# A change to a kernel

A Trainium2 kernel in raw Bass. Each change is traced through the code before it is run; then its result is given, and at the end why.

## The inputs

From the reference program:

~~~python
D_MODEL = 1024
BATCH = 1
SEQ = 256
DEPTH = 2
BLOCK = 128
EPS = 1e-6
ROPE_BASE = 10000.0
MLA_HEADS = 8
MLA_NOPE = 64
MLA_ROPE = 32
MLA_V = 64
MLA_Q_RANK = 384
MLA_KV_RANK = 256
SB_HEADS = 8
SB_DIM = 64
RET_HEADS = 8
RET_DK = 64
RET_DV = 64
BRANCH_WIDTH = 512
N_BRANCH = 3
D_FF = 4 * D_MODEL
IN_SIZES = (MLA_Q_RANK, MLA_KV_RANK, MLA_ROPE,
            SB_HEADS * SB_DIM, SB_HEADS * SB_DIM, SB_HEADS * SB_DIM,
            RET_HEADS * RET_DK, RET_HEADS * RET_DK, RET_HEADS * RET_DV, RET_HEADS * RET_DV,
            N_BRANCH * D_MODEL)
D_IN = sum(IN_SIZES)
HEAD_DIM = 64
GROUP_W = D_MODEL // 4
MIX_W = 4 * GROUP_W
DIFF_HEADS = GROUP_W // HEAD_DIM
DIFF_QK_DIM = HEAD_DIM // 2
CONV_W = GROUP_W
CONV_KERNEL = 31
GMLP_HEADS = GROUP_W // HEAD_DIM
GMLP_W = GROUP_W
CHUNK = 128
FOX_HEADS = GROUP_W // HEAD_DIM
FOX_W = GROUP_W
D_FF_2 = ((8 * D_MODEL // 3 + 127) // 128) * 128
Q_BLOCK = 128
N_MOD = 9
NEG_INF = -1e30
DIFF_Q0 = 0
GMLP0 = CONV0 + 2 * CONV_W
def setup_inputs(seed=0):
    out = dict(first_inputs(seed))
    for name, value in second_inputs(seed + 1).items():
        if name != "x":
            out[name + "_2"] = value
    return out
def setup_inputs(seed=0):
    import zlib
    import numpy as np
    out = dict(_drawn_inputs(seed))
    spreads = {}
    factors = {'mla_q_norm_g': 8.0,
     'mla_kv_norm_g': 8.0,
     'ret_norm_g': 7.299,
     'final_norm_g': 2.767,
     'diff_qk_g_2': 8.0,
     'diff_lambda_2': 8.0,
     'diff_out_g_2': 7.388,
     'conv_b_2': 8.0,
     'conv_norm_g_2': 7.107,
     'conv_norm_b_2': 35.542,
     'gmlp_norm_g_2': 8.0,
     'gmlp_norm_b_2': 40.193,
     'gmlp_bs_2': 3.734,
     'fox_qk_g_2': 8.0,
     'fox_fb_2': 33.44}
    for name, (base, spread) in spreads.items():
        noise = np.random.default_rng([zlib.crc32(name.encode()), seed]).standard_normal(out[name].shape)
        drawn = base * np.exp(spread * noise) if base else spread * noise
        out[name] = __import__('jax').numpy.asarray(drawn.astype(out[name].dtype))
    for name, factor in factors.items():
        out[name] = (out[name] * factor).astype(out[name].dtype)
    return out
~~~

## The kernel

This version passes the check below. Parts that the changes do not touch are left out, as marked.

~~~python
import math
import numpy as np
import concourse.bass as bass
from concourse import mybir
F32 = mybir.dt.float32
F32R = mybir.dt.float32r
I32 = mybir.dt.int32
ACT = mybir.ActivationFunctionType
ALU = mybir.AluOpType
AX = mybir.AxisListType
P = 128
T = 256
D = 1024
KT = D // P
# ... lines 15 to 21 stand in the diff
FF_TILES = 16
FF2_TILES = 11
MOD = 9 * D // P
ADA_Q = 4
ADA_W = 9 * D // ADA_Q
MLA_SCALE = 96 ** -0.5
SB_SCALE = 64 ** -0.5
CHUNKS1 = (
    [("cq01", "r"), ("cq2kv0", "r"), ("kv1pe", "r"), ("rq0", "r"), ("rq1", "r"), ("rk0", "r"), ("rk1", "r"),
     ("bq0", "r"), ("bq1", "r"), ("bk0", "r"), ("bk1", "r"), ("uq0", "p"), ("uq1", "p"), ("ukv", "p"),
     ("bv0", "r"), ("bv1", "r"), ("rv0", "r"), ("rv1", "r"), ("rg0", "r"), ("rg1", "r")]
    + [(f"g{j}", "r") for j in range(12)]
    + [(f"br{n}{h}", "p") for n in (1, 0, 2) for h in range(2)]
    + [(f"wo{j}", "r") for j in range(4)]
    + [("up0", "r")] + [c for j in range(1, FF_TILES) for c in ((f"up{j}", "r"), (f"dn{j - 1}", "r"))]
    + [(f"dn{FF_TILES - 1}", "r")]
)
def ffn_chunks(n):
    out = [(f"fg{n}_0", "r"), (f"fu{n}_0", "r")]
    for j in range(1, FF2_TILES):
        out += [(f"fg{n}_{j}", "r"), (f"fu{n}_{j}", "r"), (f"fd{n}_{j - 1}", "r")]
    return out + [(f"fd{n}_{FF2_TILES - 1}", "r")]
# ... lines 44 to 61 left out
for _j in range(FF_TILES):
    GROUPS1 = GROUPS1 + [(f"up{_j}", "A")]
# ... lines 64 to 66 left out
def ffn_groups(n):
    return [(f"{s}{n}_{j}", "V") for j in range(FF2_TILES) for s in ("fg", "fu")]
# ... lines 69 to 78 left out
LAST_USE.update({f"br{n}{h}": f"b{n}_{2 * h + 1}" for n in range(3) for h in range(2)})
class Plan:
    def __init__(self, chunks, groups, x_before=0):
        self.chunks = chunks
        self.index = {n: i for i, (n, _) in enumerate(chunks)}
        self.kind = dict(chunks)
        self.uses = [len(range(s, len(chunks), RAW)) for s in range(RAW)]
        self.split = [n for n, k in chunks if k == "r"]
        self.split_index = {n: i for i, n in enumerate(self.split)}
        self.split_at = {}
        for i, name in enumerate(self.split):
            if i < 2:
                continue
            event = before = self.split[i - 2]
            for p, k in chunks:
                if k == "p" and self.index[before] < self.index[p] <= self.index[name] - RAW:
                    event = LAST_USE[p]
            self.split_at.setdefault(event, []).append(i)
        self.groups = [n for n, _ in groups]
# ... lines 98 to 122 left out
SIGNALS = (
# ... lines 124 to 126 left out
    "fox_cum", "fox_l", "fox_lf", "gelu_act", "gelu_vec", "gv_ready", "hH_ready", "h_ready", "high_a", "high_b",
# ... lines 128 to 130 left out
    "pad_zero", "pv_done", "rg_exp", "rope_ready", "rstd_ready", "sb_l", "sb_ln", "sb_summed", "sb_w", "sb_z",
# ... lines 132 to 134 left out
class Machine:
    def __init__(self, nc):
# ... lines 137 to 139 left out
        self.raw = sb("raw_weights", RAW * CH)
        self.wH = sb("weights_high", 2 * CH, F32R)
        self.wL = sb("weights_low", 2 * CH, F32R)
        self.x = sb("x", KT * T)
        self.hH = sb("h_high", KT * T, F32R)
        self.hL = sb("h_low", KT * T, F32R)
# ... lines 146 to 148 left out
        self.work = sb("work", 18432)
# ... lines 150 to 162 left out
        self.raw_full = [nc.alloc_semaphore(f"raw_full{s}") for s in range(RAW)]
        self.raw_done = [nc.alloc_semaphore(f"raw_done{s}") for s in range(RAW)]
# ... lines 165 to 181 left out
    def __getitem__(self, name):
        return self.named[name]
    def raw_slot(self, plan, name):
        s = plan.index[name] % RAW
        return self.raw[:, s * CH:(s + 1) * CH]
    def halves(self, plan, name):
        b = plan.split_index[name] % 2
        return self.wH[:, b * CH:(b + 1) * CH], self.wL[:, b * CH:(b + 1) * CH]
    def bank(self, plan, name):
        return self.ps[plan.group[name] % 4]
    def const(self, name):
        at, w = CONST[name]
        return self.consts[:, at:at + w]
    def turn(self, plan, name, l):
        s, k = plan.index[name] % RAW, plan.index[name] // RAW
        before = LAYERS * PLAN1.uses[s] if plan is PLAN2 else 0
        return s, l * plan.uses[s] + (before + k + 1)
    def wait_raw(self, eng, plan, name, l):
        s, n = self.turn(plan, name, l)
        eng.wait_ge(self.raw_full[s], n * 16)
# ... lines 202 to 207 stand in the diff
    def wait_freed(self, eng, plan, name):
        e, n = plan.freed[name]
        eng.wait_ge(self.freed[e], n)
    def wait_consumed(self, eng, plan, name):
        if name in plan.group:
            self.wait_full(eng, plan, name)
        else:
            downs = [n for n in plan.split if n not in plan.group]
            eng.wait_ge(self["down_used"], downs.index(name) + 1)
def split_high(act, m, plan, l, i):
    name = plan.split[i]
    raw, (high, _) = m.raw_slot(plan, name), m.halves(plan, name)
    m.wait_raw(act, plan, name, l)
    if i >= 2:
# ... lines 222 to 239 stand in the diff
class Steps:
    def __init__(self, eng, sem):
        self.eng, self.sem, self.n = eng, sem, 0
    def __call__(self, ins):
        self.n += 1
        ins.then_inc(self.sem, 1)
        self.eng.wait_ge(self.sem, self.n)
def sq_tiles(m):
    return m.scratch[:, 0:KT * T]
def h_temp(m):
    return m.work[:, 15360:15360 + KT * T]
def rms(m):
    return m.rs[:, 0:T]
def softplus(act, m, step, to, z):
    step(act.activation(to, z, ACT.Abs))
    step(act.activation(to, to, ACT.Exp, scale=-1.0))
    act.activation(to, to, ACT.Ln, bias=1.0).then_inc(m["softplus_done"], 1)
def log_sigmoid(dve, m, to, z, n):
    dve.wait_ge(m["softplus_done"], n)
    return dve.scalar_tensor_tensor(to, z, 0.0, to, ALU.min, ALU.subtract)
# ... lines 260 to 281 left out
def norm_vector(dve, m, k, gain, shift):
# ... lines 283 to 287 left out
    def low(j):
        dve.wait_ge(m["ht_ready"], 8 * k + 2 * j + 2)
        dve.wait_ge(m["hH_ready"], 8 * k + 2 * j + 2)
        if shift is None:
            c = slice(2 * j * T, (2 * j + 2) * T)
            dve.tensor_tensor(m.hL[:, c], h_temp(m)[:, c], m.hH[:, c].bitcast(F32), ALU.subtract).then_inc(m["h_ready"], 2)
        else:
            for t in (2 * j, 2 * j + 1):
                c = slice(t * T, (t + 1) * T)
                dve.scalar_tensor_tensor(m.hL[:, c], h_temp(m)[:, c], shift(t), m.hH[:, c].bitcast(F32), ALU.add,
                                         ALU.subtract).then_inc(m["h_ready"], 1)
    temp(0)
    for j in range(4):
        if j < 3:
            temp(j + 1)
        low(j)
def pe_begin(pe, m, plan, name):
    g = plan.group[name]
    if g >= 4:
        m.wait_freed(pe, plan, plan.groups[g - 4])
def pe_norm(pe, m, plan, k, name):
    pe_begin(pe, m, plan, name)
    for kt in range(KT):
        if kt % 2 == 0:
            pe.wait_ge(m["sq_ready"], 4 * k + kt // 2 + 1)
        mm = pe.matmul(m.bank(plan, name)[:, 0:T], m.const("ones"), sq_tiles(m)[:, kt * T:(kt + 1) * T],
                       start=(kt == 0), stop=(kt == KT - 1))
    mm.then_inc(m.bank_full[plan.group[name] % 4], 1)
def three(pe, out, aH, aL, bH, bL, start, stop):
    pe.matmul(out, aH, bH, start=start, stop=False, skip_group_check=True)
    pe.matmul(out, aH, bL, start=False, stop=False, skip_group_check=True)
    return pe.matmul(out, aL, bH, start=False, stop=stop, skip_group_check=True)
# ... lines 320 to 329 stand in the diff
        t = slice(kt * T, (kt + 1) * T)
        mm = three(pe, out, wH[:, c], wL[:, c], m.hH[:, t], m.hL[:, t], kt == 0, kt == KT - 1)
    if ft == 1:
        mm.then_inc(m.bank_full[plan.group[name] % 4], 1)
def pe_pair(pe, m, plan, l, name, h_wait=None):
    pe_tile(pe, m, plan, l, name, 0, h_wait)
# ... lines 336 to 345 stand in the diff
                       kt == 0, kt == KT - 1)
    mm.then_inc(m.bank_full[plan.group[name] % 4], 1)
def pe_down(pe, m, plan, l, name, j, steps, count):
    m.wait_split(pe, plan, name, l)
    pe.wait_ge(m["uL_ready"], count)
    wH, wL = m.halves(plan, name)
    for ft in range(KT):
        out = m.ps[4 + ft // 2][:, (ft % 2) * T:(ft % 2 + 1) * T]
        for kt in range(2):
            c = slice(kt * D + ft * P, kt * D + ft * P + P)
            u = slice((j % 2) * 512 + kt * T, (j % 2) * 512 + kt * T + T)
            mm = three(pe, out, wH[:, c], wL[:, c], m.uH[:, u], m.uL[:, u],
                       j == 0 and kt == 0 and ft % 2 == 0, j == steps - 1 and kt == 1)
    mm.then_inc(m["down_used"], 1)
def hidden_high(act, m, j, count):
    if count > 2:
        act.wait_ge(m["down_used"], count - 2)
    c = slice((j % 2) * 512, (j % 2) * 512 + 512)
    act.activation(m.uH[:, c], hidden(m, j), ACT.Copy).then_inc(m["uH_ready"], 1)
def hidden_low(dve, m, j, count):
    dve.wait_ge(m["uH_ready"], count)
    c = slice((j % 2) * 512, (j % 2) * 512 + 512)
    dve.tensor_tensor(m.uL[:, c], hidden(m, j), m.uH[:, c].bitcast(F32), ALU.subtract).then_inc(m["uL_ready"], 1)
def hidden(m, j):
    return m.work[:, 9216 + (j % 2) * 512:9216 + (j % 2) * 512 + 512]
def engine_layer_end(eng, m, n):
    eng.drain().then_inc(m.layer_end, 1)
    eng.wait_ge(m.layer_start, n + 1)
# ... lines 374 to 494 left out
def pe_layer1(pe, m, l):
    plan = PLAN1
# ... lines 497 to 520 left out
    for g in range(4):
# ... lines 522 to 525 left out
        w = m.raw_slot(plan, f"uq{g // 2}")
# ... lines 527 to 532 left out
    w = m.raw_slot(plan, "ukv")
# ... lines 534 to 544 left out
    for tt in range(2):
        name = f"kv{tt}"
        pe_begin(pe, m, plan, name)
        for kt in range(2):
            mm = pe.matmul(m.bank(plan, name)[:, :], latent_n(m, 3 + kt)[:, tt * P:(tt + 1) * P],
# ... lines 550 to 581 left out
    def branch(n, j):
        name, chunk = f"b{n}_{j}", f"br{n}{j // 2}"
# ... lines 584 to 586 left out
        w = m.raw_slot(plan, chunk)
# ... lines 588 to 611 left out
    for j in range(FF_TILES):
        pe_pair(pe, m, plan, l, f"up{j}", 1 if j == 0 else None)
        if j > 0:
            pe_down(pe, m, plan, l, f"dn{j - 1}", j - 1, FF_TILES, j)
        if j % 4 == 0 and j > 0:
            pe_mod(pe, m, plan, j // 4 - 1)
    pe_down(pe, m, plan, l, f"dn{FF_TILES - 1}", FF_TILES - 1, FF_TILES, FF_TILES)
    pe_mod(pe, m, plan, 3)
def pe_out(pe, m, plan, l, name, order):
    pe_begin(pe, m, plan, name)
    m.wait_split(pe, plan, name, l)
    wH, wL = m.halves(plan, name)
# ... lines 624 to 636 left out
def mix_low(dve, m, source, pair, n):
    dve.wait_ge(m["mix_high"], n + 1)
    c = slice(2 * pair * T, (2 * pair + 2) * T)
    dve.tensor_tensor(m.hL[:, c], source(m, 2 * pair, 2), m.hH[:, c].bitcast(F32), ALU.subtract).then_inc(m["mix_low"], 1)
# ... lines 641 to 648 left out
def act_layer1(act, m, l, ada):
    plan = PLAN1
    A = m.freed["A"]
    step = Steps(act, m["act_step"])
    def full(name):
        m.wait_full(act, plan, name)
        if name in plan.split_index:
            at_event(split_high, act, m, plan, l, name)
# ... lines 657 to 680 left out
    for g in range(4):
        name, chunk = f"uq{g}", plan.index[f"uq{g // 2}"]
        full(name)
        for i in range(2):
# ... lines 685 to 687 left out
            elif g % 2 == 1:
                ins.then_inc(m.raw_done[chunk % RAW], 2)
        at_event(split_high, act, m, plan, l, name)
    for name in ("kn3", "kv0", "kv1"):
        at_event(split_high, act, m, plan, l, name)
# ... lines 693 to 751 left out
    for name in ("b0_3", "b2_1"):
        m.wait_freed(act, plan, name)
        at_event(split_high, act, m, plan, l, name)
# ... lines 755 to 766 left out
    norm_high(act, m, 1, None)
    full("wo3")
    for j in range(FF_TILES):
        full(f"up{j}")
        if j >= 2:
            act.wait_ge(m["u_ready"], j - 1)
        act.activation(relu_temp(m, j), m.bank(plan, f"up{j}")[:, :], ACT.Relu).then_inc(A, 1)
        if j > 0:
            at_event(split_high, act, m, plan, l, f"dn{j - 1}")
        act.wait_ge(m["u_ready"], j + 1)
        hidden_high(act, m, j, j + 1)
        if j > 0:
            act.wait_ge(m["mac_done"], 2 * j)
        if j < FF_TILES - 1:
            ada_load(j + 1)
def vec_layer1(dve, m, l):
    plan = PLAN1
    V = m.freed["V"]
    step = Steps(dve, m["vec_step"])
    step(dve.tensor_copy(m.v1[:, :], m.vec1[:, bass.ds(l * NV1, NV1)]))
# ... lines 787 to 799 stand in the diff
    for t in range(5):
        g, r = (g1("cq", t), m.rs[:, 0:T]) if t < 3 else (g1("ckv", t - 3), m.rs[:, T:2 * T])
        dve.scalar_tensor_tensor(latent_n(m, t), latent(m, t), g, r, ALU.mult, ALU.mult).then_inc(m["cqn_ready"], 1)
    cos_m, sin_m = m.trig[:, 0:T], m.trig[:, T:2 * T]
    sin_r = m.trig[:, 3 * T:4 * T]
    for g in range(4):
        full(f"rsw{g}")
        t1 = rope_temp(m, g)
        dve.tensor_tensor(tiles(t1, 2), tiles(m.bank(plan, f"rsw{g}")[:, :], 2), wide(sin_r, 2), ALU.mult).then_inc(V, 1)
        m.wait_freed(dve, plan, f"rsw{g}")
        dve.wait_ge(m["cos_done"], g + 1)
        dve.tensor_tensor(ret_qk(m, 2 * g, 2), ret_qk(m, 2 * g, 2), t1, ALU.add).then_inc(m["rope_ready"], 1)
    full("psw")
    t1 = rope_temp(m, 4)
    dve.tensor_tensor(t1[:, 0:T], m.bank(plan, "psw")[:, 0:T], sin_m, ALU.mult).then_inc(V, 1)
    m.wait_freed(dve, plan, "psw")
    dve.wait_ge(m["cos_done"], 5)
    dve.tensor_tensor(tiles(mla_k(m, 0, HEADS)[64:96], HEADS), wide(latent(m, 5)[64:96], HEADS), wide(t1[64:96, 0:T], HEADS),
                      ALU.add).then_inc(m["key_rope_ready"], 1)
# ... lines 819 to 825 stand in the diff
    for tt in range(2):
        full(f"kv{tt}")
        for i in range(2):
            ins = dve.tensor_copy(mla_v(m)[:, tt * 512 + i * T:tt * 512 + (i + 1) * T],
                                  m.bank(plan, f"kv{tt}")[:, i * T:(i + 1) * T])
            if i == 1:
# ... lines 832 to 838 stand in the diff
        dve.tensor_tensor(tiles(t1, 2)[0:96], tiles(m.bank(plan, f"qsw{g}")[:, :], 2)[0:96], wide(sin_m[0:96], 2),
                          ALU.mult).then_inc(V, 1)
        m.wait_freed(dve, plan, f"qsw{g}")
        dve.wait_ge(m["cos_done"], 6 + g)
        dve.tensor_tensor(mla_q(m, 2 * g, 2)[0:96], mla_q(m, 2 * g, 2)[0:96], t1[0:96], ALU.add).then_inc(m["mla_rope_ready"], 1)
    for name in ("bv0", "bv1", "rv0", "rv1"):
        full(name)
    for g in range(2):
        full(f"rg{g}")
        log_sigmoid(dve, m, gates(m, 2 * g, 2), m.bank(plan, f"rg{g}")[:, :], g + 1).then_inc(m["rg_log"], 1)
    for g in range(2):
        dve.wait_ge(m["rg_exp"], g + 1)
        dve.tensor_tensor(ret_gate(m, 2 * g, 2), m.bank(plan, f"rg{g}")[:, :], gates(m, 2 * g, 2), ALU.mult).then_inc(V, 1)
    def log_weights(i):
        dve.wait_ge(m["sb_summed"], i - SB + 1)
        step(dve.tensor_tensor(z_buf(m, i), z_buf(m, i), m.ps[6][:, 0:384], ALU.add))
        dve.scalar_tensor_tensor(z_buf(m, i), z_buf(m, i), 0.0, m.const("neg_tr"), ALU.min, ALU.add).then_inc(m["sb_w"], 1)
    for s in range(TASKS + 2):
        if s < SB:
            dve.wait_ge(m["scored"], s + 1)
# ... lines 859 to 863 left out
        elif s < MLA:
# ... lines 865 to 872 left out
            step(dve.tensor_tensor(m_buf(m, s), m_buf(m, s), l_buf(m), ALU.subtract))
# ... lines 874 to 901 left out
    for g in range(2):
        full(f"ym{g}")
        c = branch_in(m, 8 + 2 * g, 2)
        dve.tensor_tensor(c, c, m.bank(plan, f"ym{g}")[:, :], ALU.subtract).then_inc(V, 1)
    def branch(n, j):
        name, chunk = f"b{n}_{j}", plan.index[f"br{n}{j // 2}"]
        m.wait_full(dve, plan, name)
        for i in range(2):
# ... lines 910 to 915 left out
            elif j % 2 == 1:
                ins.then_inc(m.raw_done[chunk % RAW], 2)
        if n != 1:
            add = dve.tensor_tensor(comb(m, 2 * j, 2), comb(m, 2 * j, 2), m.scratch[:, 2048 + (j % 2) * 512:2560 + (j % 2) * 512], ALU.add)
            if n == 2:
                add.then_inc(m["comb_ready"], 1)
            else:
                step(add)
    dve.wait_ge(m["gate_ready"], 12)
    for j in range(4):
        branch(1, j)
    for g in range(2):
        dve.wait_ge(m["yrstd_ready"], g + 1)
        for i in range(2):
            t = 2 * g + i
            r = m.scratch[:, 1024 + t * T:1024 + (t + 1) * T]
            step(dve.scalar_tensor_tensor(branch_in(m, 8 + t), branch_in(m, 8 + t), g1("ret", t), r, ALU.mult, ALU.mult))
        c = branch_in(m, 8 + 2 * g, 2)
        dve.tensor_tensor(c, c, ret_gate(m, 2 * g, 2), ALU.mult).then_inc(m["y_ready"], 1)
    for j in range(4):
        branch(0, j)
# ... lines 937 to 943 stand in the diff
        name = f"wo{j}"
        m.wait_full(dve, plan, name)
# ... lines 946 to 954 stand in the diff
            dve.wait_ge(m.ada_full[i % 4], l * 128 + (16 * (i // 4) + 16))
            ck = m.small[:, 32 + kt:33 + kt]
            if kt == 0:
                if q >= 2:
                    m.wait_full(dve, plan, f"ada{q - 2}")
                dve.tensor_scalar(ada_acc(m, q), ada_slot(m, i), ck, None, ALU.mult).then_inc(m["mac_done"], 1)
            else:
                dve.wait_ge(m["mac_done"], i)
                dve.scalar_tensor_tensor(ada_acc(m, q), ada_slot(m, i), ck, ada_acc(m, q), ALU.mult, ALU.add).then_inc(m["mac_done"], 1)
    def mods(q):
        name = f"ada{q}"
        m.wait_full(dve, plan, name)
        w = ADA_W // P
        b = m.vec2[:, bass.ds(l * NV2 + (VEC2["ada_b"][0] + q * w), w)]
        dve.tensor_tensor(m.mod[:, q * w:(q + 1) * w], m.bank(plan, name)[:, 0:w], b, ALU.add).then_inc(V, 1)
    for j in range(FF_TILES):
        m.wait_freed(dve, plan, f"up{j}")
        r = relu_temp(m, j)
# ... lines 973 to 981 stand in the diff
        hidden_low(dve, m, j, j + 1)
        macs(j)
        if j % 4 == 1 and j > 4:
            mods(j // 4 - 1)
    dve.wait_ge(m["down_used"], FF_TILES)
    for b in range(4):
        c = slice(b * 512, b * 512 + 512)
        dve.tensor_tensor(m.x[:, c], m.x[:, c], m.ps[4 + b][:, :], ALU.add).then_inc(m.x_ready, 1)
    mods(3)
    m.wait_freed(dve, plan, "ada3")
# ... lines 992 to 1002 stand in the diff
            c = tiles(ret_qk(m, 2 * g, 2), 2)
            pool.tensor_tensor(c, c, wide(cos_r, 2), ALU.mult).then_inc(m["cos_done"], 1)
        elif name == "psw":
            m.wait_full(pool, plan, name)
            pool.wait_ge(m["cqn_ready"], 5)
            pool.tensor_tensor(latent(m, 5), latent(m, 5), cos_m, ALU.mult).then_inc(m["cos_done"], 1)
        elif name.startswith("qsw"):
            g = int(name[3:])
# ... lines 1011 to 1018 stand in the diff
def diff_qk(m, t, n=1):
    return m.work[:, 1672 + t * T:1672 + (t + n) * T]
def diff_v(m):
    return m.work[:, 2696:3208]
PAD = 30
CW = T + PAD
POOL_TAPS = 8
def conv_in(m, t, tap):
    return m.work[:, 3208 + t * CW + tap:3208 + t * CW + tap + T]
def conv_acc(m, t, n=1):
    return m.work[:, 3780 + t * T:3780 + (t + n) * T]
def gmlp_u(m, t=0, n=2):
    return m.work[:, 4292 + t * T:4292 + (t + n) * T]
def gmlp_v(m):
    return m.work[:, 4804:5316]
def fox_qk(m, t, n=1):
    return m.work[:, 5316 + t * T:5316 + (t + n) * T]
def fox_v(m):
    return m.work[:, 6340:6852]
def mixed(m, t, n=1):
# ... lines 1039 to 1043 left out
def fox_spread(m, h, tt):
    return m.work[:, 11776 + (2 * h + tt) * P:11904 + (2 * h + tt) * P]
# ... lines 1046 to 1072 left out
def pe_layer2(pe, m, l):
    plan = PLAN2
    def done(name, mm):
        mm.then_inc(m.bank_full[plan.group[name] % 4], 1)
    def ffn(n, before, norm):
        for j in range(FF2_TILES):
            pe_pair(pe, m, plan, l, f"fg{n}_{j}", norm if j == 0 else None)
            pe_pair(pe, m, plan, l, f"fu{n}_{j}")
            if j > 0:
                pe_down(pe, m, plan, l, f"fd{n}_{j - 1}", j - 1, FF2_TILES, before + j)
        pe_down(pe, m, plan, l, f"fd{n}_{FF2_TILES - 1}", FF2_TILES - 1, FF2_TILES, before + FF2_TILES)
    def head_mean(name, mean, k):
        pe_begin(pe, m, plan, name)
        pe.wait_ge(m["z_sq"], k + 1)
        done(name, pe.matmul(m.bank(plan, name)[:, :], m.const(mean), head_sq(m, k), start=True, stop=True))
    def fill(name):
# ... lines 1089 to 1091 left out
        elif name in plan.split_index and name != "ff":
            pe_pair(pe, m, plan, l, name)
        elif name == "ff":
            pe_begin(pe, m, plan, name)
            m.wait_split(pe, plan, name, l)
            wH, wL = m.halves(plan, name)
            for tt in range(2):
                for kt in range(KT):
                    t = slice(kt * T + tt * P, kt * T + tt * P + P)
                    c = slice(kt * 256, kt * 256 + 4)
                    mm = three(pe, b[:, tt * 4:tt * 4 + 4], m.hH[:, t], m.hL[:, t], wH[:, c], wL[:, c], kt == 0, kt == KT - 1)
            done(name, mm)
# ... lines 1104 to 1107 left out
        elif name == "cum":
# ... lines 1109 to 1112 left out
            done(name, pe.matmul(b[:, 4:8], m.const("tri_le"), cols(m, FOX_LF + 4, 4), start=False, stop=True))
        elif name.startswith("cb"):
# ... lines 1115 to 1119 left out
            done(name, pe.matmul(b[:, 128:256], fox_spread(m, h, 1), m.const("tri_le"), start=False, stop=True))
        elif name in ("gs0", "gs1"):
# ... lines 1122 to 1130 left out
            done(name, mm)
        elif name == "cm":
# ... lines 1133 to 1136 left out
            done(name, mm)
        elif name == "cv":
# ... lines 1139 to 1142 left out
            done(name, mm)
        elif name == "do":
            pe_begin(pe, m, plan, name)
            pe.wait_ge(m["o_sq"], 2)
            done(name, pe.matmul(b[:, :], m.const("mean64"), head_sq(m, 0), start=True, stop=True))
# ... lines 1148 to 1161 left out
    def turn(f):
        if f > 0:
            pe.wait_ge(m["a_copied"], f)
        pe.wait_ge(m["p_ready"], f + 1)
        for b in range(3):
            mm = pe.transpose(m.ps[6][:, b * P:(b + 1) * P], z_buf(m, task_of(f))[:, b * P:(b + 1) * P], m.const("ident"))
        mm.then_inc(m["turned"], 1)
# ... lines 1169 to 1193 left out
    for s in range(TASKS2 + 2):
# ... lines 1195 to 1198 left out
        if finished(s - 1) is not None:
            turn(finished(s - 1))
# ... lines 1201 to 1207 left out
    ffn(2, FF2_TILES, 2)
def mod_col(m, k, t):
    return m.mod[:, 8 * k + t:8 * k + t + 1]
def act_layer2(act, m, l, row2):
    plan = PLAN2
# ... lines 1213 to 1215 left out
    def full(name):
        m.wait_full(act, plan, name)
        at_event(split_high, act, m, plan, l, name)
    def norm(k, name):
# ... lines 1220 to 1237 left out
        elif k == 1:
            at_event(split_high, act, m, plan, l, f"fd1_{FF2_TILES - 1}")
        else:
            full("mo3")
    def ffn(n, before):
        for j in range(FF2_TILES):
            name = f"fg{n}_{j}"
            full(name)
            if j >= 2:
                m.wait_freed(act, plan, f"fu{n}_{j - 2}")
# ... lines 1248 to 1251 left out
            full(f"fu{n}_{j}")
            m.wait_freed(act, plan, f"fu{n}_{j}")
            if j > 0:
                at_event(split_high, act, m, plan, l, f"fd{n}_{j - 1}")
# ... lines 1256 to 1276 left out
    def extras(s):
# ... lines 1278 to 1283 left out
        elif s == 4:
            at_event(split_high, act, m, plan, l, "ff")
# ... lines 1286 to 1367 left out
                               ACT.Square).then_inc(m["o_sq"], 1)
            to = mixed(m, pair if pair < 2 else 4 + pair)
            act.activation(to, m.ps[7][:, (pair % 2) * T:(pair % 2 + 1) * T], ACT.Copy).then_inc(m["y_copied"], 1)
        extras(s)
    act.wait_ge(m["y_copied"], 4)
    mix_high(act, m, mixed, MIX_ORDER[3])
    norm(2, "n3")
    ffn(2, FF2_TILES)
def vec_layer2(dve, m, l):
    plan = PLAN2
    V = m.freed["V"]
    step = Steps(dve, m["vec_step"])
    step(dve.tensor_copy(m.v2[:, :], m.vec2[:, bass.ds(l * NV2, NV2)]))
    step(dve.tensor_copy(m.mod[:, :], m.mods[:, bass.ds(l * MOD, MOD)]))
    def v2(name, t=0, n=1):
        at = VEC2[name][0] + t
        return m.v2[:, at:at + n]
    for k in range(3):
        dve.scalar_tensor_tensor(m.modx[:, 8 * k:8 * k + 8], m.mod[:, 24 * k + 8:24 * k + 16], 1.0, v2("norm", 8 * k, 8),
                                 ALU.add, ALU.mult)
# ... lines 1388 to 1397 stand in the diff
        for j in range(FF2_TILES):
            e, fg, fu = gate_temp(m, j), f"fg{n}_{j}", f"fu{n}_{j}"
            full(fg)
            log_sigmoid(dve, m, e, m.bank(plan, fg)[:, :], before + j + 1 + (SIGMOIDS2 if before else 0)).then_inc(m["fgate_log"], 1)
            dve.wait_ge(m["fgate_exp"], before + j + 1)
            dve.tensor_tensor(e, m.bank(plan, fg)[:, :], e, ALU.mult).then_inc(V, 1)
            m.wait_freed(dve, plan, fg)
            m.wait_full(dve, plan, fu)
# ... lines 1406 to 1414 stand in the diff
            hidden_low(dve, m, j, before + j + 1)
        dve.wait_ge(m["down_used"], before + FF2_TILES)
        at = 24 if n == 1 else 32
        for t in range(KT):
            c = slice(t * T, (t + 1) * T)
            ins = dve.scalar_tensor_tensor(m.x[:, c], m.ps[4 + t // 2][:, (t % 2) * T:(t % 2 + 1) * T], m.modx[:, at + t:at + t + 1],
                                           m.x[:, c], ALU.mult, ALU.add)
            if t % 2 == 1:
                ins.then_inc(m.x_ready, 1)
    def head_gain(k, qk, gain):
        dve.wait_ge(m["z_rstd"], k + 1)
        dve.scalar_tensor_tensor(qk, qk, gain, head_rs(m, k), ALU.mult, ALU.mult).then_inc(m["z_ready"], 1)
    def gelu_cube(k, z):
        t = gelu_temp(m)
        dve.wait_ge(m["gelu_act"], 2 * k + 1)
        step(dve.tensor_scalar(t, t, 0.044715 * GELU, GELU, ALU.mult, ALU.add))
        dve.tensor_tensor(t, t, z, ALU.mult).then_inc(m["gelu_vec"], 1)
    def gelu_log(k):
        dve.wait_ge(m["gelu_vec"], 3 * k + 1)
        log_sigmoid(dve, m, temp(m), gelu_temp(m), FF2_TILES + 2 + k).then_inc(m["gelu_vec"], 1)
# ... lines 1435 to 1448 left out
    def extras(s):
        if s == 1:
# ... lines 1451 to 1457 left out
            dve.wait_ge(m["pad_zero"], 1)
# ... lines 1459 to 1462 left out
        elif s == 4:
# ... lines 1464 to 1469 left out
            dve.scalar_tensor_tensor(cols(m, FOX_LF, 8), cols(m, FOX_Y, 8), 0.0, cols(m, FOX_L, 8), ALU.min,
                                     ALU.subtract).then_inc(m["fox_lf"], 1)
            dve.wait_ge(m["fox_lf"], 1)
            for h in range(4):
                for tt in range(2):
                    dve.tensor_scalar(fox_spread(m, h, tt), m.const("ones"), cols(m, FOX_LF + 4 * tt + h), None,
# ... lines 1476 to 1486 left out
        elif s == 7:
# ... lines 1488 to 1495 left out
            for tt in range(2):
                v = gmlp_v(m)[:, tt * T:(tt + 1) * T]
                step(dve.bn_stats(cols(m, STAT, 6), v))
                step(dve.bn_aggr(cols(m, STAT + 6, 2), cols(m, STAT, 6)))
                dve.tensor_copy(cols(m, STAT + 10 + tt), cols(m, STAT + 6))
                ins = dve.tensor_copy(cols(m, STAT + 12 + tt), cols(m, STAT + 7))
                ins.then_inc(m["ln_stat"], 1) if tt == 1 else step(ins)
            dve.wait_ge(m["ln_rstd"], 1)
            v = [gmlp_v(m)[:, tt * T:(tt + 1) * T] for tt in range(2)]
            for tt in range(2):
                ins = dve.tensor_scalar(v[tt], v[tt], cols(m, STAT + 10 + tt), cols(m, STAT + 16 + tt), ALU.subtract, ALU.mult)
# ... lines 1507 to 1525 left out
                step(dve.scalar_tensor_tensor(c, c, v2("cng", t), temp(m)[:, 0:T], ALU.mult, ALU.mult))
                dve.tensor_scalar(c, c, v2("cnb", t), None, ALU.add).then_inc(m["conv_normed"], 1)
            dve.wait_ge(m["conv_normed"], 2)
            gelu_mult(1, gmlp_u(m))
            m.wait_freed(dve, plan, "gs1")
            dve.tensor_tensor(mixed(m, 4, 2), mixed(m, 4, 2), gmlp_u(m), ALU.mult).then_inc(m["o_ready"], 2)
        elif s == 10:
            log_sigmoid(dve, m, conv_gate(m), conv_acc(m, 0, 2), FF2_TILES + 4).then_inc(m["conv_log"], 1)
        elif s == 11:
            dve.wait_ge(m["conv_exp"], 2)
            dve.tensor_tensor(mixed(m, 2, 2), conv_acc(m, 0, 2), conv_gate(m), ALU.mult).then_inc(m["o_ready"], 2)
            dve.wait_ge(m["z_rstd"], 5)
            dve.wait_ge(m["y_copied"], 2)
            o = mixed(m, 0, 2)
            dve.scalar_tensor_tensor(o, o, cols(m, 91), head_rs(m, 0), ALU.mult, ALU.mult).then_inc(m["o_ready"], 2)
        for n in {11: (0,), 13: (1, 2)}.get(s, ()):
            mix_low(dve, m, mixed, MIX_ORDER[n], n)
    def mask(h):
        m.wait_full(dve, plan, f"cb{h}")
        b, neg, to = m.bank(plan, f"cb{h}"), m.const("neg_nat"), fox_mask(m, h)
        dve.tensor_tensor(to[:, 0:128], neg[:, 0:128], b[:, 0:128], ALU.subtract)
# ... lines 1547 to 1556 stand in the diff
    step(dve.tensor_tensor(temp(m)[:, 32:64], lv[:, 64:96], lv[:, 96:128], ALU.mult))
    dve.tensor_reduce(m.small[:, 92:94], tiles(temp(m)[:, 0:64], 2), AX.X, ALU.add).then_inc(m["lam_sum"], 1)
    init = m.consts[:, bass.ds(l + CONST["lam_init"][0], 1)]
    step(dve.tensor_copy(m.small[:, 94:95], init))
    dve.wait_ge(m["lam_exp"], 1)
    step(dve.tensor_tensor(m.small[:, 95:96], m.small[:, 93:94], m.small[:, 92:93], ALU.subtract))
    step(dve.tensor_tensor(cols(m, LAM), m.small[:, 95:96], m.small[:, 94:95], ALU.subtract))
    step(dve.tensor_scalar(m.small[:, 95:96], m.small[:, 94:95], -1.0, 1.0, ALU.mult, ALU.add))
    step(dve.tensor_tensor(cols(m, 91), m.small[:, 95:96], v2("dout"), ALU.mult))
    step(dve.tensor_scalar(cols(m, 90), v2("fqk", 0), SB_SCALE, None, ALU.mult))
    for name in ("dq", "dk", "dv"):
        full(name)
    head_gain(0, diff_qk(m, 0, 2), v2("dqk", 0))
    head_gain(1, diff_qk(m, 2, 2), v2("dqk", 1))
    full("cg")
    log_sigmoid(dve, m, conv_gate(m), m.bank(plan, "cg")[:, :], FF2_TILES + 1).then_inc(V, 1)
    for s in range(TASKS2 + 2):
        k = 8 + 8 * (s % 2)
        z = z_buf(m, s)
        if s < TASKS2:
# ... lines 1577 to 1600 left out
            if s < FOX and s % 2 == 1:
                step(dve.tensor_scalar(m.small[:, k + 6:k + 8], m.small[:, k + 6:k + 8], cols(m, LAM), None, ALU.mult))
                z0 = z_buf(m, s - 1)
                step(dve.scalar_tensor_tensor(z[:, 0:128], z[:, 0:128], m.small[:, k + 6:k + 7], z0[:, 0:128], ALU.mult, ALU.add))
                dve.scalar_tensor_tensor(z[:, 128:384], z[:, 128:384], m.small[:, k + 7:k + 8], z0[:, 128:384], ALU.mult,
                                         ALU.add).then_inc(m["p_ready"], 1)
            else:
                step(dve.tensor_scalar(z[:, 0:128], z[:, 0:128], m.small[:, k + 6:k + 7], None, ALU.mult))
                last = dve.tensor_scalar(z[:, 128:384], z[:, 128:384], m.small[:, k + 7:k + 8], None, ALU.mult)
                last.then_inc(m["p_ready"], 1) if s >= FOX else step(last)
        extras(s)
        if s == 1:
            conv(1)
    mix_low(dve, m, mixed, MIX_ORDER[3], 3)
    for j in range(4):
        name = f"mo{j}"
        m.wait_full(dve, plan, name)
        for t in (2 * j, 2 * j + 1):
            c = slice(t * T, (t + 1) * T)
            ins = dve.scalar_tensor_tensor(m.x[:, c], m.bank(plan, name)[:, (t % 2) * T:(t % 2 + 1) * T], mod_col(m, 5, t), m.x[:, c],
# ... lines 1621 to 1634 stand in the diff
        for k in range(first, last):
            z = m.work[:, 3208 + k:3208 + k + 2 * CW].rearrange("p (t c) -> p t c", t=2)[:, :, 0:T]
            w = m.v2[:, at + k:at + k + 32:31].unsqueeze(2).to_broadcast([P, 2, T])
            if k == 0:
                step(pool.tensor_tensor(acc, z, w, ALU.mult))
            else:
# ... lines 1641 to 1658 stand in the diff
            pool.tensor_tensor(w, w, wide(m.const("tri_le"), 4), ALU.mult).then_inc(m["ws_ready"], 1)
            pool.memset(m.work[:, 3208:3208 + PAD], 0.0)
            pool.memset(m.work[:, 3208 + CW:3208 + CW + PAD], 0.0).then_inc(m["pad_zero"], 1)
TWO_PI = (6.28125, 0.0019350051879882812, 2 * math.pi - 6.28125 - 0.0019350051879882812)
ROUND = 12582912.0
def setup_positions(m):
    return m.work[:, 5 * T:6 * T].bitcast(I32)
def setup_condition(m, n=0):
    return m.work[:, 6 * T + 8 * n:6 * T + 8 * n + 8]
def vec_setup(dve, m):
    step = Steps(dve, m["vec_step"])
    step(dve.memset(m.small[:, 0:1], EPS))
    dve.wait_ge(m.loaded[0], 16)
    dve.wait_ge(m.loaded[1], 16)
    ang, n, pos = m.trig[:, :], m.work[:, 0:4 * T], m.work[:, 4 * T:5 * T]
    step(dve.tensor_copy(pos, setup_positions(m)))
    for k in range(2):
        ins = dve.tensor_scalar(tiles(ang[:, 2 * k * T:(2 * k + 2) * T], 2), wide(pos, 2), m.const("freq")[:, k:k + 1], None, ALU.mult)
    step(ins)
    for k in range(2):
# ... lines 1679 to 1681 left out
    step(dve.tensor_scalar(n, n, ROUND, None, ALU.subtract))
# ... lines 1683 to 1704 left out
def vec_final(dve, m):
    dve.wait_ge(m["rstd_ready"], 1)
    dve.wait_ge(m["sq_ready"], 4)
    for t in range(KT):
# ... lines 1709 to 1711 left out
def build(nc, x, pos, c, consts, vec1, vec2, row2, stream1, stream2, ada, out):
    m = Machine(nc)
    with nc.Block() as block:
        @block.sync
        def _(sp):
            for s in range(RAW):
                sp.sem_inc(m.raw_done[s], 2)
# ... lines 1719 to 1723 left out
            for plan, stream in ((PLAN1, stream1), (PLAN2, stream2)):
                n = len(plan.chunks)
                with sp.Fori(0, LAYERS) as l:
                    for i, (name, _) in enumerate(plan.chunks):
                        s, k = m.turn(plan, name, l)
                        sp.wait_ge(m.raw_done[s], k * 2)
                        sp.dma_start(m.raw[:, s * CH:(s + 1) * CH],
# ... lines 1731 to 1735 left out
        def _(act):
# ... lines 1737 to 1747 left out
        def _(dve):
# ... lines 1749 to 1759 left out
        def _(pool):
# ... lines 1761 to 1769 left out
        def _(pe):
# ... lines 1771 to 1823 left out
def first_chunk(name, a, l):
# ... lines 1825 to 1843 left out
    if key == "up":
        return packed(a["w_up"][l][:, n * 256:(n + 1) * 256], 8)
    if key == "dn":
        return packed(a["w_down"][l][n * 256:(n + 1) * 256], 2)
    return packed(w[:, at[key] + n * 256:at[key] + (n + 1) * 256], 8)
def second_chunk(name, a, l):
# ... lines 1850 to 1858 left out
    half = 256 * FF2_TILES
# ... lines 1860 to 1863 left out
def stream(plan, chunk, a):
    out = np.zeros((LAYERS * len(plan.chunks), P, CH), np.float32)
    for l in range(LAYERS):
        for i, (name, _) in enumerate(plan.chunks):
# ... lines 1868 to 1870 left out
def laid_out(a):
# ... lines 1872 to 1903 left out
    ada = a["ada_w_2"].reshape(LAYERS, KT, P, ADA_Q, ADA_W).transpose(0, 3, 1, 2, 4).reshape(LAYERS * 32, P, ADA_W)
    x = a["x"][0].T.reshape(KT, P, T).transpose(1, 0, 2).reshape(P, KT * T)
# ... lines 1906 to 1910 left out
def kernel(**inputs):
# ... lines 1912 to 1919 left out
    out = nc.dram_tensor("out_x", (P, KT * T), F32, kind="ExternalOutput").ap()
    build(nc, *args, out)
    got = run_bass_kernel_spmd(nc, [arrays], core_ids=[0]).results[0]["out_x"]
    return np.ascontiguousarray(got.reshape(P, KT, T).transpose(2, 1, 0).reshape(1, T, D))
~~~

## The check

Each version is built for the chip and then run in the instruction-level simulator with its race detector on. The run must end, and the outputs must be finite and agree with the reference within bounds. A version can fail by a data race, a semaphore race, a deadlock, NaN or inf, wrong values, a read of memory that it has not written, or a refusal by the build. The simulator fills memory that was never written with NaN and refuses most reads of bytes that still belong to an earlier tile.

## Change 1, to the kernel above

~~~diff
--- before.py
+++ after.py
@@ -15,7 +15,7 @@
 LAYERS = 2
 EPS = 1e-6
 CH = 2048
-SPLIT = 1280
+SPLIT = 1024
 RAW = 3
 BIG = -1.0e30
 HEADS = 8
@@ -202,6 +202,9 @@
     def wait_split(self, eng, plan, name, l):
         s, n = self.turn(plan, name, l)
         eng.wait_ge(self.raw_done[s], n * 2 + 2)
+    def wait_split_first(self, eng, plan, name, l):
+        s, n = self.turn(plan, name, l)
+        eng.wait_ge(self.raw_done[s], n * 2 + 1)
     def wait_full(self, eng, plan, name):
         g = plan.group[name]
         eng.wait_ge(self.bank_full[g % 4], g // 4 + 1)
@@ -222,18 +225,14 @@
         m.wait_consumed(act, plan, plan.split[i - 2])
     act.activation(high[:, 0:SPLIT], raw[:, 0:SPLIT], ACT.Copy).then_inc(m["high_a"], 1)
     act.activation(high[:, SPLIT:CH], raw[:, SPLIT:CH], ACT.Copy).then_inc(m["high_b"], 1)
-def split_low_pool(pool, m, plan, l, i):
+def split_low(dve, m, plan, l, i):
     name = plan.split[i]
     raw, (high, low) = m.raw_slot(plan, name), m.halves(plan, name)
-    pool.wait_ge(m["high_a"], i + 1)
-    pool.tensor_tensor(low[:, 0:SPLIT], raw[:, 0:SPLIT], high[:, 0:SPLIT].bitcast(F32),
-                       ALU.subtract).then_inc(m.raw_done[plan.index[name] % RAW], 1)
-def split_low_vector(dve, m, plan, l, i):
-    name = plan.split[i]
-    raw, (high, low) = m.raw_slot(plan, name), m.halves(plan, name)
+    done = m.raw_done[plan.index[name] % RAW]
+    dve.wait_ge(m["high_a"], i + 1)
+    dve.tensor_tensor(low[:, 0:SPLIT], raw[:, 0:SPLIT], high[:, 0:SPLIT].bitcast(F32), ALU.subtract).then_inc(done, 1)
     dve.wait_ge(m["high_b"], i + 1)
-    dve.tensor_tensor(low[:, SPLIT:CH], raw[:, SPLIT:CH], high[:, SPLIT:CH].bitcast(F32),
-                      ALU.subtract).then_inc(m.raw_done[plan.index[name] % RAW], 1)
+    dve.tensor_tensor(low[:, SPLIT:CH], raw[:, SPLIT:CH], high[:, SPLIT:CH].bitcast(F32), ALU.subtract).then_inc(done, 1)
 def at_event(split, eng, m, plan, l, name):
     for i in plan.split_at.get(name, ()):
         split(eng, m, plan, l, i)
@@ -320,10 +319,12 @@
 def pe_tile(pe, m, plan, l, name, ft, h_wait=None):
     if ft == 0:
         pe_begin(pe, m, plan, name)
-        m.wait_split(pe, plan, name, l)
+        m.wait_split_first(pe, plan, name, l)
     wH, wL = m.halves(plan, name)
     out = m.bank(plan, name)[:, ft * T:(ft + 1) * T]
     for kt in range(KT):
+        if ft == 0 and kt == KT // 2:
+            m.wait_split(pe, plan, name, l)
         if h_wait is not None and kt % 2 == 0 and ft == 0:
             pe.wait_ge(m["h_ready"], 8 * h_wait + kt + 2)
         c = slice(kt * 256 + ft * P, kt * 256 + ft * P + P)
@@ -336,10 +337,12 @@
     pe_tile(pe, m, plan, l, name, 1)
 def pe_tokens(pe, m, plan, l, name):
     pe_begin(pe, m, plan, name)
-    m.wait_split(pe, plan, name, l)
+    m.wait_split_first(pe, plan, name, l)
     wH, wL = m.halves(plan, name)
     for tt in range(2):
         for kt in range(KT):
+            if tt == 0 and kt == KT // 2:
+                m.wait_split(pe, plan, name, l)
             t = slice(kt * T + tt * P, kt * T + tt * P + P)
             c = slice(kt * 256, kt * 256 + 256)
             mm = three(pe, m.bank(plan, name)[:, tt * T:(tt + 1) * T], m.hH[:, t], m.hL[:, t], wH[:, c], wL[:, c],
@@ -787,13 +790,13 @@
     def g1(name, t=0):
         at = VEC1[name][0] + t
         return m.v1[:, at:at + 1]
-    split_low_vector(dve, m, plan, l, 0)
+    split_low(dve, m, plan, l, 0)
     norm_vector(dve, m, 0, lambda t: g1("mix", t), None)
-    split_low_vector(dve, m, plan, l, 1)
+    split_low(dve, m, plan, l, 1)
     def full(name):
         m.wait_full(dve, plan, name)
         if name in plan.split_index:
-            at_event(split_low_vector, dve, m, plan, l, name)
+            at_event(split_low, dve, m, plan, l, name)
     for name in ("cq01", "cq2kv0", "kv1pe", "rq0", "rq1", "rk0", "rk1"):
         full(name)
     dve.wait_ge(m["latent_rstd"], 1)
@@ -819,7 +822,7 @@
     for name in ("bq0", "bq1", "bk0", "bk1"):
         full(name)
     for name in ("uq1", "uq3"):
-        at_event(split_low_vector, dve, m, plan, l, name)
+        at_event(split_low, dve, m, plan, l, name)
     for g in range(4):
         full(f"kn{g}")
         dve.tensor_copy(mla_k(m, 2 * g, 2)[0:64], m.bank(plan, f"kn{g}")[0:64, :]).then_inc(V, 1)
@@ -832,7 +835,7 @@
                 ins.then_inc(V, 1)
             elif tt == 1:
                 ins.then_inc(m.raw_done[plan.index["ukv"] % RAW], 2)
-        at_event(split_low_vector, dve, m, plan, l, f"kv{tt}")
+        at_event(split_low, dve, m, plan, l, f"kv{tt}")
     for g in range(4):
         full(f"qsw{g}")
         t1 = rope_temp(m, g + 1)
@@ -937,7 +940,7 @@
     for j in range(4):
         branch(2, j)
     for n, name in enumerate(("b0_3", "b2_1")):
-        at_event(split_low_vector, dve, m, plan, l, name)
+        at_event(split_low, dve, m, plan, l, name)
     for j in range(4):
         mix_low(dve, m, comb, j, j)
     for j in range(4):
@@ -946,9 +949,9 @@
         c = slice(2 * j * T, (2 * j + 2) * T)
         dve.tensor_tensor(m.x[:, c], m.x[:, c], m.bank(plan, name)[:, :], ALU.add).then_inc(m.x_ready, 1)
         if j < 3:
-            at_event(split_low_vector, dve, m, plan, l, name)
+            at_event(split_low, dve, m, plan, l, name)
     norm_vector(dve, m, 1, lambda t: g1("mlp", t), None)
-    at_event(split_low_vector, dve, m, plan, l, "wo3")
+    at_event(split_low, dve, m, plan, l, "wo3")
     def macs(j):
         for i in (2 * j, 2 * j + 1):
             q, kt = i // 8, i % 8
@@ -973,9 +976,9 @@
         if j >= 2:
             dve.wait_ge(m["uH_ready"], j - 1)
         dve.tensor_tensor(hidden(m, j), r, r, ALU.mult).then_inc(m["u_ready"], 1)
-        at_event(split_low_vector, dve, m, plan, l, f"up{j}")
+        at_event(split_low, dve, m, plan, l, f"up{j}")
         if j > 0:
-            at_event(split_low_vector, dve, m, plan, l, f"dn{j - 1}")
+            at_event(split_low, dve, m, plan, l, f"dn{j - 1}")
         dve.wait_ge(m["u_ready"], j + 1)
         if j >= 2:
             dve.wait_ge(m["down_used"], j - 1)
@@ -992,11 +995,8 @@
     step(dve.tensor_copy(m.mods[:, bass.ds(l * MOD, MOD)], m.mod[:, :]))
 def pool_layer1(pool, m, l):
     plan = PLAN1
-    split_low_pool(pool, m, plan, l, 0)
-    split_low_pool(pool, m, plan, l, 1)
     cos_m, cos_r = m.trig[:, 0:T], m.trig[:, 2 * T:3 * T]
     for name in plan.groups:
-        at_event(split_low_pool, pool, m, plan, l, name)
         if name.startswith("rsw"):
             g = int(name[3:])
             m.wait_full(pool, plan, name)
@@ -1011,8 +1011,6 @@
             m.wait_full(pool, plan, name)
             c = tiles(mla_q(m, 2 * g, 2), 2)[0:96]
             pool.tensor_tensor(c, c, wide(cos_m[0:96], 2), ALU.mult).then_inc(m["cos_done"], 1)
-        elif name.startswith("up") and name != "up0":
-            at_event(split_low_pool, pool, m, plan, l, f"dn{int(name[2:]) - 1}")
 def rows(m, name, at=0, n=None):
     a, w = ROW2[name]
     return m.work[:, a + at:a + at + (n or w)]
@@ -1388,10 +1386,10 @@
     dve.tensor_scalar(m.modx[:, 24:32], m.mod[:, 16:24], 0.5, None, ALU.mult)
     dve.tensor_scalar(m.modx[:, 32:40], m.mod[:, 64:72], 0.5, None, ALU.mult).then_inc(m["mods_ready"], 1)
     dve.wait_ge(m["mods_ready"], 1)
-    split_low_vector(dve, m, plan, l, 0)
+    split_low(dve, m, plan, l, 0)
     def full(name):
         m.wait_full(dve, plan, name)
-        at_event(split_low_vector, dve, m, plan, l, name)
+        at_event(split_low, dve, m, plan, l, name)
     def norm(k):
         norm_vector(dve, m, k, lambda t: m.modx[:, 8 * k + t:8 * k + t + 1], lambda t: mod_col(m, 3 * k, t))
     def ffn(n, before):
@@ -1406,9 +1404,9 @@
             if before + j >= 2:
                 dve.wait_ge(m["uH_ready"], before + j - 1)
             dve.tensor_tensor(hidden(m, j), m.bank(plan, fu)[:, :], e, ALU.mult).then_inc(V, 1)
-            at_event(split_low_vector, dve, m, plan, l, fu)
+            at_event(split_low, dve, m, plan, l, fu)
             if j > 0:
-                at_event(split_low_vector, dve, m, plan, l, f"fd{n}_{j - 1}")
+                at_event(split_low, dve, m, plan, l, f"fd{n}_{j - 1}")
             m.wait_freed(dve, plan, fu)
             if before + j >= 2:
                 dve.wait_ge(m["down_used"], before + j - 1)
@@ -1547,10 +1545,10 @@
         dve.tensor_tensor(to[:, 128:384], neg[:, 128:384], b[:, 0:256], ALU.subtract).then_inc(V, 1)
         m.wait_freed(dve, plan, f"cb{h}")
     norm(0)
-    split_low_vector(dve, m, plan, l, 1)
+    split_low(dve, m, plan, l, 1)
     ffn(1, 0)
     norm(1)
-    at_event(split_low_vector, dve, m, plan, l, f"fd1_{FF2_TILES - 1}")
+    at_event(split_low, dve, m, plan, l, f"fd1_{FF2_TILES - 1}")
     dve.wait_ge(m.rows_full, l * 16 + 16)
     lv = rows(m, "lam")
     step(dve.tensor_tensor(temp(m)[:, 0:32], lv[:, 0:32], lv[:, 32:64], ALU.mult))
@@ -1621,14 +1619,12 @@
                                            ALU.mult, ALU.add)
         ins.then_inc(m.x_ready, 1)
         if j < 3:
-            at_event(split_low_vector, dve, m, plan, l, name)
+            at_event(split_low, dve, m, plan, l, name)
     norm(2)
-    at_event(split_low_vector, dve, m, plan, l, "mo3")
+    at_event(split_low, dve, m, plan, l, "mo3")
     ffn(2, FF2_TILES)
 def pool_layer2(pool, m, l):
     plan = PLAN2
-    split_low_pool(pool, m, plan, l, 0)
-    split_low_pool(pool, m, plan, l, 1)
     step = Steps(pool, m["pool_step"])
     def taps(first, last):
         at, acc = VEC2["conv_w"][0], tiles(conv_gate(m), 2)
@@ -1641,18 +1637,13 @@
                 step(pool.tensor_tensor(tiles(head_rs(m, 0), 2), z, w, ALU.mult))
                 step(pool.tensor_tensor(acc, acc, tiles(head_rs(m, 0), 2), ALU.add))
     for name in plan.groups:
-        at_event(split_low_pool, pool, m, plan, l, name)
         if name == "ca":
             m.wait_freed(pool, plan, "ca")
+            pool.wait_ge(m["pad_zero"], 1)
             taps(0, 2)
         elif name in ("fq", "fk", "ff"):
             at = 2 * ("fq", "fk", "ff").index(name) + 2
             taps(at, at + 2)
-        if name.startswith("fu") and not name.endswith("_0"):
-            j = int(name[4:])
-            at_event(split_low_pool, pool, m, plan, l, f"fd{name[2]}_{j - 1}")
-            if j == FF2_TILES - 1:
-                at_event(split_low_pool, pool, m, plan, l, f"fd{name[2]}_{j}")
         elif name == "n2":
             pool.wait_ge(m.rows_full, l * 16 + 16)
             w = tiles(rows(m, "wsT"), 4)
~~~

### Trace

1. The diff in order.
- `SPLIT` goes from 1280 to 1024 columns.
- `wait_split_first` is new; it waits for `raw_done[s]` at `n * 2 + 1`.
- `split_low_pool` and `split_low_vector` become one Vector function `split_low`, with two subtractions and two +1 on `raw_done`.
- `pe_tile` and `pe_tokens` start on the first half and take the full wait at `kt == KT // 2`.
- Every `split_low_vector` call in both Vector layers is renamed.
- `pool_layer1` and `pool_layer2` lose all their splits; `pool_layer2` gains `pool.wait_ge(m["pad_zero"], 1)` before `taps(0, 2)`.

2. Counts on `raw_done`. SP seeds each slot with `sp.sem_inc(m.raw_done[s], 2)`. In `turn`, the first use of slot 0 has l=0, k=0, so n=1. The DMA waits for 2, which the seed meets. The first-half wait is 3 and the full wait is 4. The Vector engine adds 1 for `low[:, 0:SPLIT]` (3) and 1 for `low[:, SPLIT:CH]` (4). The next DMA into that slot has n=2 and waits for 4. For a middle use n=5, the slot stands at 10 before, 11 after the first half and 12 after the second. At layer l the offset is `l * plan.uses[s]`, and PLAN2 adds `LAYERS * PLAN1.uses[s]`, so the last trip has the same form. The totals per chunk remain 2.

3. Can another increment meet the 2n+1 wait? With the old pair on two engines, either half could have produced the odd value. Now both come from one engine. The Trainium skill's PSUM page states that the VectorE queue is strict FIFO, and engine-attached increments fire at completion. The first-half instruction precedes the second in `split_low`, so the odd value means the first half. The "p" chunks add 2 at once (`ins.then_inc(m.raw_done[chunk % RAW], 2)`), but a slot's next DMA waits for that total before its own chunk exists, and the split needs that DMA through `wait_raw` in `split_high`. No other source can supply the odd count.

4. Does the first half cover what PE reads before the second wait? In `pe_tile`, ft=0 reads `c = slice(kt * 256 + ft * P, ...+ P)`. At kt=0 that is 0:128; at kt=3 it is 768:896, below 1024. At kt=4 the read would start at 1024, and `m.wait_split` comes before it. ft=1 follows in PE program order and needs no wait. In `pe_tokens`, kt=3 reads 768:1024, ending exactly at `SPLIT`; kt=4 is preceded by the full wait when tt=0. With the old 1280 the split was also a multiple of 256; the new code needs it to be at least 1024, and that is what the constant holds.

5. Are the high halves ready too? PE reads `wH` without waiting for `high_a`. `dve.wait_ge(m["high_a"], i + 1)` precedes the first subtraction, and its increment releases PE, so ScalarE's write of `high[:, 0:SPLIT]` is ordered transitively. The same holds for `high_b` and the second half. `ff`, `pe_out` and `pe_down` are either shown or called with the full `wait_split`; `pe_out` for the `mo` chunks and `pe_down` read columns in another order, and `pe_out` and `pe_down` keep it throughout.

6. Overwriting `low` while PE still uses chunk i-2? ScalarE calls `m.wait_consumed(act, plan, plan.split[i - 2])` before the copy that raises `high_a`. The Vector write of both halves stands behind `high_a`, hence behind PE's last matmul of chunk i-2. Raw reuse: the DMA waits for both increments, the second of which follows `high_b`, so both ScalarE reads and both Vector reads are over.

7. Deadlock by moving the first half to the Vector engine? The Vector engine already waited for `high_b` at each of these call sites, and `high_b` comes after `high_a` on ScalarE. The extra wait is weaker than the one beside it. The set of call sites is unchanged by renaming, so each index i gets both halves. PE's waits are earlier or equal, never on a later count. No new edge can close a cycle.

8. Operands: `low`, `raw` and `high.bitcast(F32)` are SBUF, same partitions, width 1024 in both halves. The Vector engine already made this form of subtraction on columns 1280:2048. All start at partition 0, so the quadrant hazard does not arise.

9. What waits leave the Pool engine in layer 1? For `rsw`, `m.wait_full(pool, plan, name)` stays and shows that PE has finished its group, so the in-place multiply of `ret_qk` comes after the source was read. `psw` also keeps `cqn_ready`, and `qsw` keeps its full wait. None relied on `high_a` for its own data as printed.

10. Layer 2 on Pool. The `if`/`elif` chain now reads `ca`, then `fq`/`fk`/`ff`, then `elif name == "n2"`, which is still reached. Removing the `fu` block lets Pool reach `n2` during the first FFN. There it waits for `rows_full`, multiplies `ws` in place and clears `work[3208:3238]` and `work[3494:3524]`. Does the first FFN use those bytes? `hidden` is 9216:10240 and `h_temp` is 15360:17408, both clear. `gate_temp` is in lines left out, as is the issue of the row DMA; nothing printed places either on 3208, so this remains the one open place. Earlier layers are closed off by `eng.drain()` and `layer_start`.

11. Pool reading its own padding. `taps` reads z at `3208 + k`, pad included, and the removed splits stood between memset and read. The new `pad_zero` wait is met by the second memset's increment in `n2`, which comes earlier in program order than `ca`. The first memset carries no increment, but each core serves the same partitions in order, and the second completes on all eight cores behind it. The wait cannot block on itself.

12. Taps for `fq`, `fk` and `ff` now run straight after `ca`. Each instruction goes through `Steps`, so the accumulator chain is ordered. z is written by the Vector engine before `ca` is freed. The scratch `head_rs(m, 0)` was read by `head_gain(0, ...)` on the Vector engine, which precedes the `extras(1)` work in program order. A later ScalarE write into it was already unbounded against `taps(0, 2)` by these splits, since no split held ScalarE back for the Pool taps, so running earlier does not add a conflict there. `v2` is stepped long before.

13. Weighing. Counts, split boundary, buffer reuse and operand legality close on printed lines. The riskiest new access is PE's read of the first 1024 weight columns before the second half exists; it is closed by `eng.wait_ge(self.raw_done[s], n * 2 + 1)` together with both increments sitting in order on one queue. The residual risk is the earlier Pool memset against unseen temporaries of the first FFN. The forecast is that the version passes.

Verdict before the run: it passes the check (chance of passing: 80 in 100).

### Result

The version passed the check. It also gave the right result on a Trainium2 chip.

## Why change 1 passed

A near version failed with a data race:

~~~text
RaceCondition: Single-core race (core 0)
READ(work) without proper synchronization with prior op WRITE(work) which is Pool instruction #26, but this READ is only synchronized with Pool instructions through #24.
Prior Instruction I-6151 :  PL Memset out=[dt.float32@work_set+3208:[[18432, 128], [1, 30]]] mode=Const constant=0 
Current Instruction I-6154 :  PL TensorTensor wait:S[vec_freed]>=24 out=[dt.float32@work_set+16384:[[18432, 128], [1, 512]]] in=[dt.float32@work_set+3208:[[18432, 128], [286, 2], [1, 256]], dt.float32@v2_set+99:[[169, 128], [31, 2], [0, 256]]] op=AluOpType.mult  update:S[pool_step]++1
~~~

From that version to this one:

~~~diff
--- before.py
+++ after.py
@@ -1640,4 +1640,5 @@
         if name == "ca":
             m.wait_freed(pool, plan, "ca")
+            pool.wait_ge(m["pad_zero"], 1)
             taps(0, 2)
         elif name in ("fq", "fk", "ff"):
~~~

The easiest place to break was Pool's read of its own padding. `pool.memset(m.work[:, 3208:3208 + PAD], 0.0)` and its partner at `3208 + CW` write 30 columns each, and `taps(0, 2)` then reads `work` from 3208 in two runs of 256, 286 apart. Nothing in `taps` itself waits for those writes.

The near version differs only by lacking `pool.wait_ge(m["pad_zero"], 1)`. Its message names the pair: memset I-6151, Pool instruction #26, and TensorTensor I-6154, which carries a `vec_freed` wait at 24 and is synchronized with Pool only through #24. The rule, from the message, is that the read must be synchronized with that earlier Pool write; program order did not satisfy it. In this version the second memset increments `pad_zero`, and waiting for it also covers the first memset ahead of it.

In the kernel before the change, the Pool splits likely gave this order: `split_low_pool` waited for `high_a`, which depended on earlier Pool increments of `raw_done`. The diff removes those waits and supplies the direct one.

The new early start of PE holds too. The first half raises `raw_done` to 2n+1, and columns 0 to 1023 are all that kt 0 to 3 read; `m.wait_split` stands at kt 4.

The trace in hindsight. Step 11 decided it: it tied the removed splits to the new `pad_zero` wait, and the near version's race confirms that pair. Steps 2 to 4 recount correctly: 2, 3, 4 for the first use, 10, 11, 12 for n=5, and column 1024 at kt 4.

Step 12 is false in "no split held ScalarE back for the Pool taps". A Pool split after earlier taps fed `raw_done`, PE waited for it, and `split_high` waited through `wait_consumed`. Its conclusion about `head_rs` therefore lacked support.

Step 12's claim about z and `ca`, step 5's column order in `pe_out`, and step 11's group order rested on left-out lines; the ids I-6151 and I-6154 agree with the last. The pass settles step 10's `gate_temp` doubt for the checked run.

To carry over. When work with semaphore waits is taken off the Pool queue, check whether those waits also ordered a Pool memset before a later Pool read of the same bytes, and whether a direct wait on the memset's own semaphore replaces them.
